# A change to a kernel

A Trainium2 kernel in Tile. Each change is traced through the code before it is run; then its result is given, and at the end why.

## The inputs

From the reference program:

~~~python
D_MODEL = 2048
BATCH = 1
SEQ = 256
DEPTH = 1
CHUNK = 64
HEAD_DIM = 128
MIX_WIDTH = D_MODEL
N_HEADS_FOX = MIX_WIDTH // (2 * HEAD_DIM)
N_HEADS_SB = MIX_WIDTH // (2 * HEAD_DIM)
WIDTH_FOX = N_HEADS_FOX * HEAD_DIM
WIDTH_SB = N_HEADS_SB * HEAD_DIM
IN_COLS = 3 * WIDTH_FOX + N_HEADS_FOX + 3 * WIDTH_SB
D_FF = ((8 * D_MODEL // 3 + 255) // 256) * 256
CONV_WIDTH = 3
Q_BLOCK = 128
EPS = 1e-6
kernel_name = "fox_stickbreak_hybrid_convffn"
_drawn_inputs = setup_inputs
def setup_inputs(seed: int = 0) -> dict:
    key = jax.random.key(seed)
    ks = jax.random.split(key, 14)
    nrm = jax.random.normal
    f32 = jnp.float32
    return {
        "x": nrm(ks[0], (BATCH, SEQ, D_MODEL), f32),
        "attn_norm": 1.0 + 0.02 * nrm(ks[1], (DEPTH, D_MODEL), f32),
        "w_in": nrm(ks[2], (DEPTH, D_MODEL, IN_COLS), f32) * D_MODEL ** -0.5,
        "b_forget": 3.0 + 0.5 * nrm(ks[3], (DEPTH, N_HEADS_FOX), f32),
        "q_norm": 1.0 + 0.02 * nrm(ks[4], (DEPTH, HEAD_DIM), f32),
        "k_norm": 1.0 + 0.02 * nrm(ks[5], (DEPTH, HEAD_DIM), f32),
        "out_norm_fox": 1.0 + 0.02 * nrm(ks[6], (DEPTH, WIDTH_FOX), f32),
        "out_norm_sb": 1.0 + 0.02 * nrm(ks[7], (DEPTH, WIDTH_SB), f32),
        "w_out": nrm(ks[8], (DEPTH, MIX_WIDTH, D_MODEL), f32) * MIX_WIDTH ** -0.5,
        "ffn_norm": 1.0 + 0.02 * nrm(ks[9], (DEPTH, D_MODEL), f32),
        "w_up": nrm(ks[10], (DEPTH, D_MODEL, 2 * D_FF), f32) * D_MODEL ** -0.5,
        "conv_w": nrm(ks[11], (DEPTH, CONV_WIDTH, 2 * D_FF), f32) * CONV_WIDTH ** -0.5,
        "conv_b": 0.02 * nrm(ks[12], (DEPTH, 2 * D_FF), f32),
        "w_down": nrm(ks[13], (DEPTH, D_FF, D_MODEL), f32) * D_FF ** -0.5,
    }
def setup_inputs(seed=0):
    import zlib
    import numpy as np
    out = dict(_drawn_inputs(seed))
    spreads = {}
    factors = {'q_norm': 6.291,
     'k_norm': 5.396,
     'out_norm_fox': 5.074,
     'out_norm_sb': 5.313,
     'ffn_norm': 4.844,
     'conv_b': 5.169}
    for name, (base, spread) in spreads.items():
        noise = np.random.default_rng([zlib.crc32(name.encode()), seed]).standard_normal(out[name].shape)
        drawn = base * np.exp(spread * noise) if base else spread * noise
        out[name] = __import__('jax').numpy.asarray(drawn.astype(out[name].dtype))
    for name, factor in factors.items():
        out[name] = (out[name] * factor).astype(out[name].dtype)
    return out
~~~

## The kernel

This version passes the check below. Lines that stand in the diff are not repeated here, as marked.

~~~python
# ... lines 1 to 5 stand in the diff
from concourse._compat import with_exitstack
F32 = mybir.dt.float32
F32R = mybir.dt.float32r
AF = mybir.ActivationFunctionType
ALU = mybir.AluOpType
AX = mybir.AxisListType
P = 128
D = 2048
S = 256
NT = S // P
KT = D // P
HD = 128
NH = 8
WF = NH * HD
IN_COLS = 6 * WF + NH
# ... lines 21 to 26 stand in the diff
C_ROW = 3 * P
R_A, R_B, R_C, R_01, R_2, R_3, R_H = 0, 1, 2, 3, 4, 5, 6
# ... lines 29 to 37 stand in the diff
    tc: tile.TileContext,
    x: bass.AP,
    attn_norm: bass.AP,
    w_in: bass.AP,
    b_forget: bass.AP,
    q_norm: bass.AP,
    k_norm: bass.AP,
    out_norm_fox: bass.AP,
    out_norm_sb: bass.AP,
    w_out: bass.AP,
    ffn_norm: bass.AP,
    w_up: bass.AP,
    conv_w: bass.AP,
    conv_b: bass.AP,
    w_down: bass.AP,
    cst: bass.AP,
    out: bass.AP,
):
    nc = tc.nc
    act, dve = nc.scalar, nc.vector
    act.preload_act_table_set("natural_log_exp_and_others")
    xf = x.rearrange("b s d -> (b s) d")
    of = out.rearrange("b s d -> (b s) d")
    wi, wo, wu, wd = w_in[0], w_out[0], w_up[0], w_down[0]
    const = ctx.enter_context(tc.tile_pool(name="const", bufs=1))
    wpool = ctx.enter_context(tc.tile_pool(name="wpool", bufs=3))
    big = ctx.enter_context(tc.tile_pool(name="big", bufs=1))
    small = ctx.enter_context(tc.tile_pool(name="small", bufs=4))
    psa = ctx.enter_context(tc.tile_pool(name="psa", bufs=4, space=bass.MemoryType.PSUM))
    psb = ctx.enter_context(tc.tile_pool(name="psb", bufs=2, space=bass.MemoryType.PSUM))
    def f32(t):
        return t.bitcast(F32)
    NC2 = 2 * NFT
    cs = const.tile([P, C_MF], F32, name="cs")
    prow = const.tile([50, P], F32, name="prow")
    crow = const.tile([NC2, 4, P], F32, name="crow")
    bf = const.tile([P, NH], F32, name="bf")
    x2 = big.tile([P, NT, D], F32, name="x2")
    xt = [x2[:, t, :] for t in range(NT)]
# ... lines 77 to 86 stand in the diff
    ones = cs[:, C_ONE : C_ONE + P]
    def row(i):
        return cs[:, C_ROW + i : C_ROW + i + 1]
    def load_parameters(masks):
        r0 = KT
        for src, n in (
            (ffn_norm, KT), (out_norm_fox, NH), (out_norm_sb, NH), (q_norm, 1), (k_norm, 1)
        ):
            nc.sync.dma_start(prow[r0 : r0 + n, :], src[0].rearrange("(n p) -> n p", p=P))
            r0 += n
        nc.sync.dma_start(cs[:, P:], cst[:, P:C_MF])
        nc.sync.dma_start(masks, cst[:, C_MF:])
# ... lines 99 to 117 stand in the diff
    def columns(dst, rows, n):
        pp = psb.tile([P, 512], F32, name="pp", tag="t")
        nc.tensor.transpose(pp[:, :n], rows, ident[:n, :n])
        dve.tensor_copy(dst, pp[:, :n])
    hT = big.tile([P, KT, 2, S], F32R, name="hT")
    def transposed_split(k, g):
        ps = psb.tile([P, 2, S], F32, name="ps_x", tag="t")
        for j in range(2):
            for t in range(NT):
                nc.tensor.transpose(
                    ps[:, j, t * P : (t + 1) * P], xt[t][:, (k + j) * P : (k + j + 1) * P], ident
                )
        for j in range(2):
            i = k + j
            act.activation(hT[:, i, 0, :], ps[:, j, :], AF.Identity, scale=g[:, i : i + 1])
            dve.scalar_tensor_tensor(
                hT[:, i, 1, :], ps[:, j, :], g[:, i : i + 1], f32(hT[:, i, 0, :]),
                op0=ALU.mult, op1=ALU.subtract,
            )
    def sums_of_squares(ss, c):
# ... lines 138 to 232 stand in the diff
            ps = psb.tile([P, 4, P], F32, name="ps_h", tag="t")
            for h in range(4):
                nc.tensor.transpose(ps[:, h, :], rows[:, h * HD : (h + 1) * HD], ident)
            act.activation(dst[:, :, t * P : (t + 1) * P], ps, AF.Identity, scale=scale)
        def fox_rows(acc, dst, g):
            rows = []
            for t in range(NT):
# ... lines 240 to 260 stand in the diff
        def attended(po, h, g, group):
            o = oT[group * NH + h]
            act.activation(o[:, 0, :], po, AF.Identity, scale=g[:, h : h + 1])
            dve.scalar_tensor_tensor(
                o[:, 1, :], po, g[:, h : h + 1], f32(o[:, 0, :]), op0=ALU.mult, op1=ALU.subtract
            )
# ... lines 267 to 310 stand in the diff
                if j == 2:
                    dve.scalar_tensor_tensor(
# ... lines 313 to 352 stand in the diff
            s0, s1 = ps[:, 0, :], ps[:, 1:3, :].rearrange("p a b -> p (a b)")
            nc.tensor.matmul(s0, q[:, :P], k[:, :P], start=True, stop=False)
            nc.tensor.matmul(s1, q[:, P:], k, start=False, stop=False)
            nc.tensor.matmul(s0, identR, maskF, start=False, stop=False)
            nc.tensor.matmul(ps[:, 2, :], identR, maskF, start=False, stop=False)
            nc.tensor.matmul(s0, cL[:, :P], cRh[:, :P], start=False, stop=False)
            nc.tensor.matmul(s1, cL[:, P:], cRh, start=False, stop=True)
            nm = small.tile([P, NT], F32, name="nm", tag="nm")
            dve.tensor_reduce(nm[:, 0:1], s0, axis=AX.X, op=ALU.max, negate=True)
            dve.tensor_reduce(nm[:, 1:2], s1, axis=AX.X, op=ALU.max, negate=True)
            l = small.tile([P, NT], F32, name="l", tag="l")
            pr = tmp.tile([P, 3, P], F32, name="pr", tag="pr")
# ... lines 365 to 370 stand in the diff
            dve.tensor_scalar(p1, p1, rl[:, 1:2], None, op0=ALU.mult)
            yield
            yield
            pt = psb.tile([P, 3, P], F32, name="ps_p", tag="s")
            for i in range(3):
                nc.tensor.transpose(pt[:, i, :], pr[:, i, :], ident)
# ... lines 377 to 414 stand in the diff
            z0, z1 = ps[:, 0:2, :].rearrange("p a b -> p (a b)"), ps[:, 2, :]
            zz = ps.rearrange("p a b -> p (a b)")
            mm = nc.tensor.matmul
            mm(z0, k[:, :P], q, start=True, stop=False)
            mm(z1, k[:, P:], q[:, P:], start=False, stop=False)
            mm(ps[:, 0, :], identR, maskS, start=False, stop=False)
            mm(z1, identR, maskS, start=False, stop=True)
            e = tmp.tile([P, 3 * P], F32, name="e", tag="pr")
# ... lines 423 to 433 stand in the diff
                mm(z0, ntri[:, :P], s[:, : 2 * P], start=False, stop=False, skip_group_check=True)
                mm(ps[:, 1, :], ntri[:, P:], s[:, 2 * P :], start=False, stop=False, skip_group_check=True)
                mm(z1, ntri[:, :P], s[:, 2 * P :], start=False, stop=i == 1, skip_group_check=True)
# ... lines 437 to 541 stand in the diff
    i, j = np.arange(P)[:, None], np.arange(P)[None, :]
    c[:, C_ID : C_ID + P] = i == j
    c[:, C_TRI : C_TRI + P] = i <= j
    c[:, C_ONE : C_ONE + P] = 1.0
    c[:, C_NTRI : C_NTRI + P] = np.where(i >= j, -1.0, 0.0)
    c[:, C_NONE : C_NONE + P] = -1.0
    c[:, C_MF : C_MF + P] = np.where(j > i, BIG, 0.0)
    c[:, C_MS : C_MS + P] = np.where(i >= j, BIG, 0.0)
    p = np.arange(P)
    r = c[:, C_ROW:C_MF]
    r[:, R_A] = p < 8
    r[:, R_B] = (p >= 8) & (p < 16)
    r[:, R_C] = (p >= 16) & (p < 32)
    r[:, R_01] = p < 16
    r[:, R_2] = np.where((p >= 16) & (p < 24), -1.0, 0.0)
    r[:, R_3] = np.where((p >= 24) & (p < 32), -1.0, 0.0)
    for h in range(NH):
        r[:, R_H + h] = (p % NH == h) & (p < 32)
    return c
_INS = [
    "x", "attn_norm", "w_in", "b_forget", "q_norm", "k_norm", "out_norm_fox", "out_norm_sb",
    "w_out", "ffn_norm", "w_up", "conv_w", "conv_b", "w_down",
]
_OUTS = [((1, S, D), "float32")]
def kernel(**inputs):
    import numpy as _np
    import concourse.bacc as _bacc
    import concourse.tile as _tile
    from concourse import mybir as _mybir
    from concourse.bass_utils import run_bass_kernel_spmd as _run
    nc = _bacc.Bacc("TRN2", target_bir_lowering=False, num_devices=1)
    given = {name: _np.ascontiguousarray(inputs[name]) for name in _INS}
    given["cst"] = _constants()
    arrays, args = {}, []
    for name, a in given.items():
        arrays[f"in_{name}_dram"] = a
        args.append(nc.dram_tensor(f"in_{name}_dram", a.shape, _mybir.dt.from_np(a.dtype), kind="ExternalInput").ap())
# ... lines 579 to 585 stand in the diff
    return got[0]
~~~

## The check

Each version is built for the chip and then run in the instruction-level simulator with its race detector on. The run must end, and the outputs must be finite and agree with the reference within bounds. A version can fail by a data race, a semaphore race, a deadlock, NaN or inf, wrong values, a read of memory that it has not written, or a refusal by the build. The simulator fills memory that was never written with NaN and refuses most reads of bytes that still belong to an earlier tile. Tile gives a tile its slot at its first write; tiles of one tag take their slots in the order in which the code first writes them, while other ready work may be reordered; a deadlock over slots is found when the kernel is built.

## Change 1, to the kernel above

~~~diff
--- before.py
+++ after.py
@@ -1,5 +1,6 @@
 from collections import deque
 from contextlib import ExitStack
+from functools import partial
 import concourse.bass as bass
 import concourse.tile as tile
 from concourse import mybir
@@ -21,6 +22,8 @@
 DFF = 5632
 NFT = DFF // P
 EPS = 1e-6
+ET = mybir.EngineType
+MANUAL = {ET.PE, ET.Activation, ET.DVE, ET.SP}
 BIG = -1.0e30
 QSCALE = HD ** -0.5
 C_ID, C_TRI, C_ONE = (P * i for i in range(3))
@@ -29,9 +32,10 @@
 C_MF = C_ROW + R_H + NH
 C_MS, C_NTRI, C_NONE = (C_MF + P * i for i in range(1, 4))
 C_COLS = C_MF + 4 * P
-AHEAD = 200
-WINDOW = 2
-FFN_PARTS = [(0, 16), (16, 32), (32, 44)]
+FFN_PARTS = [(0, 12), (12, 28), (28, 44)]
+HALVES = 4
+WINDOW = 3
+SPACING = 2
 @with_exitstack
 def hybrid_layer(
     ctx: ExitStack,
@@ -77,10 +81,9 @@
     xp = xf.rearrange("(t p) d -> p t d", p=P)
     def load_x(k, n):
         nc.sync.dma_start(x2[:, :, k * P : (k + n) * P], xp[:, :, k * P : (k + n) * P])
-    with tc.high_priority(offset=AHEAD):
-        load_x(0, 2)
-        nc.sync.dma_start(cs[:, :P], cst[:, :P])
-        nc.sync.dma_start(prow[:KT, :], attn_norm[0].rearrange("(n p) -> n p", p=P))
+    load_x(0, 2)
+    nc.sync.dma_start(cs[:, :P], cst[:, :P])
+    nc.sync.dma_start(prow[:KT, :], attn_norm[0].rearrange("(n p) -> n p", p=P))
     ident = cs[:, C_ID : C_ID + P]
     tri = cs[:, C_TRI : C_TRI + P]
     tri_one = cs[:, C_TRI : C_TRI + 2 * P]
@@ -99,19 +102,22 @@
         nc.sync.dma_start(bf, b_forget.to_broadcast([P, NH]))
         nc.sync.dma_start(crow[:, :3, :], conv_w[0].rearrange("w (n p) -> n w p", p=P))
         nc.sync.dma_start(crow[:, 3, :], conv_b[0].rearrange("(n p) -> n p", p=P))
-    def rsqrt(out_, ss, scale, n):
-        a = small.tile([P, n], F32, name="rs_a", tag=f"rs_a{n}")
-        y = small.tile([P, n], F32, name="rs_y", tag=f"rs_y{n}")
-        u = small.tile([P, n], F32, name="rs_u", tag=f"rs_u{n}")
+    def rsqrt(out_, ss, scale, shape):
+        n = shape[-1]
+        a = small.tile(shape, F32, name="rs_a", tag=f"rs_a{n}")
+        y = small.tile(shape, F32, name="rs_y", tag=f"rs_y{n}")
+        u = small.tile(shape, F32, name="rs_u", tag=f"rs_u{n}")
         dve.tensor_scalar(a, ss, scale, EPS, op0=ALU.mult, op1=ALU.add)
         act.activation(y, a, AF.Ln)
         act.activation(y, y, AF.Exp, scale=-0.5)
+        yield
         dve.tensor_tensor(u, a, y, op=ALU.mult)
         dve.tensor_tensor(u, u, y, op=ALU.mult)
         dve.tensor_scalar(u, u, -0.5, 1.5, op0=ALU.mult, op1=ALU.add)
         dve.tensor_tensor(out_, y, u, op=ALU.mult)
     pcol = const.tile([P, 50], F32, name="pcol")
     ga = const.tile([P, KT], F32, name="ga")
+    ccol = const.tile([P, 4, NC2], F32, name="ccol")
     g_ffn = pcol[:, KT : 2 * KT]
     g_fox, g_sb = pcol[:, 2 * KT : 2 * KT + NH], pcol[:, 2 * KT + NH : 2 * KT + 2 * NH]
     g_q, g_k = pcol[:, 48:49], pcol[:, 49:50]
@@ -138,95 +144,205 @@
         for t in range(NT):
             junk = tmp.tile([P, 512], F32, name="junk", tag="raw", bufs=4)
             act.activation(junk, xt[t][:, c * 512 : (c + 1) * 512], AF.Square, accum_out=ss[:, t, c : c + 1])
-    def token_factors(ss, n):
-        rstd = const.tile([P, NT], F32, name=f"rstd{n}")
+    R = {}
+    def token_factors(rstd, ss, n, copies):
         ssum = small.tile([P, NT], F32, name="ssum", tag="ssum")
         dve.tensor_reduce(ssum, ss, axis=AX.X, op=ALU.add)
-        rsqrt(rstd, ssum, 1.0 / D, NT)
+        yield from rsqrt(rstd, ssum, 1.0 / D, [P, NT])
+        yield
         dg = []
         for t in range(NT):
             dg.append(small.tile([P, P], F32, name="dg", tag="dg", bufs=2))
             dve.tensor_scalar(dg[t], ident, rstd[:, t : t + 1], None, op0=ALU.mult)
-        return rstd, dg
-    def in_every_partition(dg, n):
-        R = const.tile([P, S], F32, name=f"R{n}")
+        yield
+        yield
         pr = psb.tile([P, S], F32, name="pr", tag="t")
         for t in range(NT):
             nc.tensor.matmul(pr[:, t * P : (t + 1) * P], ones, dg[t], start=t == 0, stop=t == NT - 1)
-        dve.tensor_copy(R, pr)
-        return R
-    waiting = deque()
+        for i, c in enumerate(copies):
+            R[n, i] = const.tile([P, S], F32, name=f"R{n}{i}")
+            dve.tensor_scalar(R[n, i], pr, c, None, op0=ALU.mult)
+    waiting, active = deque(), []
+    since = SPACING
     def step():
-        for g in list(waiting)[:WINDOW]:
+        nonlocal since
+        since += 1
+        if waiting and len(active) < WINDOW and since >= SPACING:
+            active.append(waiting.popleft())
+            since = 0
+        for g in list(active):
             if next(g, g) is g:
-                waiting.remove(g)
+                active.remove(g)
     def finish():
-        while waiting:
+        while waiting or active:
             step()
-    def weights(src, a, b):
-        raw = wpool.tile([P, 2048], F32, name="w_raw", tag="w_raw")
-        hi = wpool.tile([P, 2048], F32R, name="w_hi", tag="w_hi", bufs=2)
-        lo = wpool.tile([P, 2048], F32R, name="w_lo", tag="w_lo", bufs=2)
-        n = a * b
-        r3 = raw[:, :n].rearrange("p (a b) -> p a b", a=a)
-        with tc.high_priority(offset=AHEAD):
-            nc.sync.dma_start(r3, src)
-            act.copy(hi[:, :n], raw[:, :n])
-            dve.tensor_tensor(lo[:, :n], raw[:, :n], f32(hi[:, :n]), op=ALU.subtract)
-        return (
-            hi[:, :n].rearrange("p (a b) -> p a b", a=a),
-            lo[:, :n].rearrange("p (a b) -> p a b", a=a),
-        )
+    def unfinished():
+        return list(waiting) + active
+    def after(first):
+        while any(g in waiting or g in active for g in first):
+            yield
     def rows_of(w, k0, n, c0, cols):
         return w[k0 * P : (k0 + n) * P, c0 : c0 + cols].rearrange("(k p) c -> p k c", p=P)
-    def token_major(lhs, w, k0, nk, c0, cols, pieces=None, before=None):
-        acc = [psa.tile([P, 512], F32, name=f"acc{t}", tag="acc") for t in range(NT)]
+    plan, n_loaded, n_split = [], 0, 0
+    loaded, split = deque(), deque()
+    def load_piece():
+        nonlocal n_loaded
+        if n_loaded == len(plan):
+            return
+        src, a, b = plan[n_loaded]
+        raw = wpool.tile([P, 2048], F32, name="w_raw", tag="w_raw")
+        raw = raw[:, : a * b].rearrange("p (a b) -> p a b", a=a)
+        nc.sync.dma_start(raw, src)
+        n_loaded += 1
+        h = 4 if b == 2 * P else 2
+        for i in range(0, a, h):
+            loaded.append((raw[:, i : i + h, :], h, b, i + h == a))
+    def split_half():
+        nonlocal n_split
+        if not loaded:
+            return
+        raw, a, b, last = loaded.popleft()
+        hi = wpool.tile([P, 1024], F32R, name="w_hi", tag="w_hi", bufs=HALVES)
+        lo = wpool.tile([P, 1024], F32R, name="w_lo", tag="w_lo", bufs=HALVES)
+        hi = hi[:, : a * b].rearrange("p (a b) -> p a b", a=a)
+        lo = lo[:, : a * b].rearrange("p (a b) -> p a b", a=a)
+        act.copy(hi, raw)
+        dve.tensor_tensor(lo, raw, f32(hi), op=ALU.subtract)
+        n_split += 1
+        split.append((hi, lo))
+        if last:
+            load_piece()
+    tasks, n_used = deque(), 0
+    def token_major(lhs, w, k0, nk, c0, cols, done):
         k = 0
-        for n in pieces or [4] * (nk // 4):
-            if before:
-                before(k, n)
-            hi, lo = weights(rows_of(w, k0 + k, n, c0, cols), n, cols)
+        while k < nk:
+            n = 2 if not plan or len(plan) == 1 else 4
+            plan.append((rows_of(w, k0 + k, n, c0, cols), n, cols))
+            k += n
+        def run():
+            acc = [psa.tile([P, 512], F32, name=f"acc{t}", tag="acc") for t in range(NT)]
+            for k in range(0, nk, 2):
+                hi, lo = yield
+                for t in range(NT):
+                    o = acc[t][:, :cols]
+                    for i in range(2):
+                        lh = lhs(k + i)
+                        lhi = lh[:, 0, t * P : (t + 1) * P]
+                        llo = lh[:, 1, t * P : (t + 1) * P]
+                        nc.tensor.matmul(o, lhi, hi[:, i, :], start=k + i == 0, stop=False)
+                        nc.tensor.matmul(o, lhi, lo[:, i, :], start=False, stop=False)
+                        nc.tensor.matmul(o, llo, hi[:, i, :], start=False, stop=k + i == nk - 1)
+            done(acc)
+            yield
+        tasks.append((run, nk // 2))
+    n_acc = 0
+    def feature_major(w, c0, spare, done):
+        for kh in range(2):
+            plan.append((rows_of(w, 8 * kh, 8, c0, 2 * P), 8, 2 * P))
+        def run():
+            nonlocal n_acc
+            acc = []
+            for j in range(2):
+                pool, tag = (psa, "acc") if n_acc % 3 or not spare else (psb, "s")
+                acc.append(pool.tile([P, 512], F32, name="pu", tag=tag))
+            n_acc += 1
+            for k0 in range(0, KT, 4):
+                hi, lo = yield
+                for i in range(4):
+                    k = k0 + i
+                    for j in range(2):
+                        fs = slice(j * P, (j + 1) * P)
+                        nc.tensor.matmul(
+                            acc[j], hi[:, i, fs], hT[:, k].rearrange("p a b -> p (a b)"),
+                            start=k == 0, stop=False,
+                        )
+                        nc.tensor.matmul(
+                            acc[j][:, S:], lo[:, i, fs], hT[:, k, 0, :], start=False, stop=k == KT - 1
+                        )
+            done(acc)
+            yield
+        tasks.append((run, KT // 4))
+    def run_tasks(count, opening=None):
+        nonlocal n_used
+        for _ in range(count):
+            run, n = tasks.popleft()
+            g = run()
+            next(g)
             for i in range(n):
-                first, last = k + i == 0, k + i == nk - 1
-                lh = lhs(k + i)
-                for t in range(NT):
-                    lhi = lh[:, 0, t * P : (t + 1) * P]
-                    llo = lh[:, 1, t * P : (t + 1) * P]
-                    o = acc[t][:, :cols]
-                    nc.tensor.matmul(o, lhi, hi[:, i, :], start=first, stop=False)
-                    nc.tensor.matmul(o, lhi, lo[:, i, :], start=False, stop=False)
-                    nc.tensor.matmul(o, llo, hi[:, i, :], start=False, stop=last)
-            k += n
-            step()
-        return acc
-    n_acc = 0
-    def feature_major(w, c0, spare):
-        nonlocal n_acc
-        acc = []
+                if opening:
+                    opening(i)
+                g.send(split.popleft())
+                n_used += 1
+                step()
+                if not opening:
+                    for _ in range(2):
+                        if n_split - n_used < HALVES:
+                            split_half()
+            opening = None
+    nu, n_up = 6, 0
+    ups, conv, gT = [], {}, {}
+    def convolved(acc, f0):
+        nonlocal n_up
+        while (2, 0) not in R:
+            yield
+        us = []
         for j in range(2):
-            pool, tag = (psa, "acc") if n_acc % 3 or not spare else (psb, "s")
-            acc.append(pool.tile([P, 512], F32, name="pu", tag=tag))
-        n_acc += 1
-        for kh in range(2):
-            hi, lo = weights(rows_of(w, 8 * kh, 8, c0, 2 * P), 8, 2 * P)
-            for i in range(8):
-                k = 8 * kh + i
-                for j in range(2):
-                    fs = slice(j * P, (j + 1) * P)
-                    nc.tensor.matmul(
-                        acc[j], hi[:, i, fs], hT[:, k].rearrange("p a b -> p (a b)"),
-                        start=k == 0, stop=False,
-                    )
-                    nc.tensor.matmul(
-                        acc[j][:, S:], lo[:, i, fs], hT[:, k, 0, :], start=False, stop=k == KT - 1
-                    )
-            step()
-        return acc
+            us.append(ups[n_up % nu])
+            n_up += 1
+        for j in range(2):
+            t2 = ff.tile([P, S], F32, name="t2", tag="t2")
+            act.copy(t2, acc[j][:, S:])
+            dve.tensor_tensor(t2, acc[j][:, :S], t2, op=ALU.add)
+            dve.tensor_tensor(us[j][:, 2:], t2, R[2, 0], op=ALU.mult)
+        yield
+        for j in range(2):
+            f, u = f0 + j, us[j]
+            a = conv[f] = ff.tile([P, S], F32, name="cv", tag="cv", bufs=6)
+            act.activation(
+                a, u[:, 2:], AF.Identity, scale=ccol[:, 2, f : f + 1], bias=ccol[:, 3, f : f + 1]
+            )
+            for w in range(2):
+                dve.scalar_tensor_tensor(
+                    a, u[:, w : w + S], ccol[:, w, f : f + 1], a, op0=ALU.mult, op1=ALU.add
+                )
+        yield
+    def gates_of(acc, f0):
+        yield from convolved(acc, f0)
+        for f in (f0, f0 + 1):
+            act.activation(conv[f], conv[f], AF.Silu)
+        yield
+    def values_of(acc, f0):
+        yield from convolved(acc, NFT + f0)
+        for f in (f0, f0 + 1):
+            sg, v = conv.pop(f), conv.pop(NFT + f)
+            dve.tensor_tensor(sg, sg, v, op=ALU.mult)
+            g2 = gT[f] = ff.tile([P, 2, S], F32R, name="g2", tag="g2", bufs=24)
+            act.copy(g2[:, 0, :], sg)
+            dve.tensor_tensor(g2[:, 1, :], sg, f32(g2[:, 0, :]), op=ALU.subtract)
+        yield
+    def up_projected(acc, f0, kind):
+        waiting.append(kind(acc, f0))
+    def down_projected(acc, c, last):
+        for t in range(NT):
+            xs = xt[t][:, c * 512 : (c + 1) * 512]
+            dve.tensor_tensor(xs, acc[t], xs, op=ALU.add)
+            if last:
+                nc.sync.dma_start(of[t * P : (t + 1) * P, c * 512 : (c + 1) * 512], xs)
+    def feed_forward():
+        for f_lo, f_hi in FFN_PARTS:
+            for f in range(f_lo, f_hi, 2):
+                feature_major(wu, f * P, True, partial(up_projected, f0=f, kind=gates_of))
+                feature_major(wu, (NFT + f) * P, True, partial(up_projected, f0=f, kind=values_of))
+            for c in range(4):
+                token_major(
+                    lambda k, f=f_lo: gT[f + k], wd, f_lo, f_hi - f_lo, 512 * c, 512,
+                    partial(down_projected, c=c, last=f_hi == NFT),
+                )
     with ExitStack() as actx:
         at = actx.enter_context(tc.tile_pool(name="at", bufs=1))
         tmp = actx.enter_context(tc.tile_pool(name="tmp", bufs=2))
-        def project(c0, cols, **kw):
-            return token_major(lambda k: hT[:, k], wi, 0, KT, c0, cols, **kw)
+        def project(c0, cols, done):
+            token_major(lambda k: hT[:, k], wi, 0, KT, c0, cols, done)
         def scaled(dst, ps, t):
             act.activation(dst, ps, AF.Identity, scale=rstd1[:, t : t + 1])
         def to_heads(dst, rows, t, scale):
@@ -240,21 +356,26 @@
                 raw = tmp.tile([P, 512], F32, name="raw", tag="raw", bufs=4)
                 scaled(raw, acc[t], t)
                 rows.append(raw)
-            for t in range(NT):
-                raw = rows[t]
-                r3 = raw.rearrange("p (h d) -> p h d", h=4)
-                sq = tmp.tile([P, 512], F32, name="sq", tag="raw", bufs=4)
-                dve.tensor_tensor(sq, raw, raw, op=ALU.mult)
-                ss = small.tile([P, 4], F32, name="ss", tag="ss")
-                dve.tensor_reduce(ss, sq.rearrange("p (h d) -> p h d", h=4), axis=AX.X, op=ALU.add)
-                r = small.tile([P, 4], F32, name="r", tag="r")
-                rsqrt(r, ss, 1.0 / HD, 4)
-                dve.tensor_tensor(r3, r3, r.unsqueeze(2).to_broadcast([P, 4, HD]), op=ALU.mult)
-            yield
-            yield
-            for t in range(NT):
-                to_heads(dst, rows[t], t, g)
+            def rest():
+                ss = small.tile([P, NT, 4], F32, name="ss", tag="ss")
+                for t in range(NT):
+                    sq = tmp.tile([P, 512], F32, name="sq", tag="raw", bufs=4)
+                    dve.tensor_tensor(sq, rows[t], rows[t], op=ALU.mult)
+                    dve.tensor_reduce(ss[:, t, :], sq.rearrange("p (h d) -> p h d", h=4), axis=AX.X, op=ALU.add)
+                    yield
+                r = small.tile([P, NT, 4], F32, name="r", tag="r")
+                yield from rsqrt(r, ss, 1.0 / HD, [P, NT, 4])
+                for t in range(NT):
+                    r3 = rows[t].rearrange("p (h d) -> p h d", h=4)
+                    dve.tensor_tensor(
+                        r3, r3, r[:, t, :].unsqueeze(2).to_broadcast([P, 4, HD]), op=ALU.mult
+                    )
                 yield
+                yield
+                for t in range(NT):
+                    to_heads(dst, rows[t], t, g)
+                    yield
+            waiting.append(rest())
         oT = [at.tile([P, 2, S], F32R, name=f"oT{h}") for h in range(2 * NH - 4)]
         oT += [hT[:, KT - 4 + i] for i in range(4)]
         ssq = [at.tile([P, S], F32, name=f"ssq{i}") for i in range(2)]
@@ -267,44 +388,61 @@
             if h == 0:
                 act.activation(ssq[group], po, AF.Square)
             else:
-                sq = tmp.tile([P, S], F32, name="osq", tag="t1", bufs=3)
+                sq = tmp.tile([P, S], F32, name="osq", tag="t1", bufs=4)
                 act.activation(sq, po, AF.Square)
                 dve.tensor_tensor(ssq[group], ssq[group], sq, op=ALU.add)
-        def opening(k, n):
-            if k % 4 and k > 2:
-                return
-            n = 2 if k < 4 else 4
-            with tc.high_priority(offset=AHEAD):
-                if k == 0:
-                    columns(ga, prow[:KT, :], KT)
-                else:
-                    load_x(k, n)
-                for j in range(k, k + n, 2):
-                    transposed_split(j, ga)
-        acc_q0 = project(0, 512, pieces=(2,) * 8, before=opening)
+        ss1 = const.tile([P, NT, 4], F32, name="ss1")
+        rstd1 = const.tile([P, NT], F32, name="rstd1")
         masks = tmp.tile([P, 4 * P], F32, name="masks", tag="raw", bufs=4)
-        load_parameters(masks)
-        ss1 = const.tile([P, NT, 4], F32, name="ss1")
-        for c in range(4):
-            sums_of_squares(ss1, c)
-        rstd1, dg1 = token_factors(ss1, 1)
-        columns(pcol, prow, 50)
         identR = at.tile([P, P], F32R, name="identR")
         masksR = at.tile([P, 4 * P], F32R, name="masksR")
-        dve.tensor_copy(identR, ident)
-        dve.tensor_copy(masksR, masks)
         maskF, maskS, ntri = masksR[:, :P], masksR[:, P : 2 * P], masksR[:, 2 * P :]
         gq = const.tile([P, 1], F32, name="gq")
-        dve.tensor_scalar(gq, g_q, QSCALE, None, op0=ALU.mult)
+        def opening(i):
+            if i == 0:
+                columns(ga, prow[:KT, :], KT)
+                load_piece()
+                load_x(2, 2)
+                load_piece()
+                load_x(4, 4)
+                load_piece()
+                load_x(8, 4)
+                transposed_split(0, ga)
+                split_half()
+                load_x(12, 4)
+            if i < KT // 2 - 1:
+                transposed_split(2 * i + 2, ga)
+            split_half()
+            if i % 2 and i > 1:
+                sums_of_squares(ss1, i // 2 - 1)
+            if i == 5:
+                load_parameters(masks)
+            if i == KT // 2 - 1:
+                sums_of_squares(ss1, 3)
+        def parameter_columns():
+            dve.tensor_copy(identR, ident)
+            dve.tensor_copy(masksR, masks)
+            columns(pcol, prow, 50)
+            dve.tensor_scalar(gq, g_q, QSCALE, None, op0=ALU.mult)
+            yield
+            for i in range(4):
+                columns(ccol[:, i, :], crow[:, i, :], NC2)
+                yield
         def heads_tile(name):
             return at.tile([P, 4, S], F32, name=name, tag="qk", bufs=4)
-        qT0 = heads_tile("qA0")
-        waiting.append(fox_rows(acc_q0, qT0, gq))
-        step()
+        heads = {}
+        def first_queries(acc):
+            g = token_factors(rstd1, ss1, 1, (1.0, QSCALE))
+            next(g)
+            next(g)
+            waiting.append(g)
+            waiting.append(parameter_columns())
+            heads["qA0"] = heads_tile("qA0")
+            fox_rows(acc, heads["qA0"], gq)
+        project(0, 512, first_queries)
         vA = at.tile([P, NT, WF], F32, name="vA")
         lf = at.tile([P, NT, NH], F32, name="lf")
-        for j in range(3):
-            acc = project(2 * WF + 344 * j, 344)
+        def values(acc, j):
             n = 344 if j < 2 else 336
             for t in range(NT):
                 scaled(vA[:, t, 344 * j : 344 * j + n], acc[t][:, :n], t)
@@ -313,40 +451,56 @@
                         lf[:, t, :], acc[t][:, 336:344], rstd1[:, t : t + 1], bf,
                         op0=ALU.mult, op1=ALU.add,
                     )
-        chi = at.tile([P, S], F32R, name="chi")
+            if j == 2:
+                waiting.append(gates())
+        for j in range(3):
+            project(2 * WF + 344 * j, 344, partial(values, j=j))
         cL = at.tile([P, S], F32R, name="cL")
         cR = at.tile([P, S], F32, name="cR")
         def gates():
-            la = tmp.tile([P, NT, NH], F32, name="la", tag="la")
+            la = tmp.tile([P, NT, NH], F32, name="la", tag="la", bufs=1)
             act.activation(la, lf, AF.Abs)
             act.activation(la, la, AF.Exp, scale=-1.0)
             act.activation(la, la, AF.Ln, bias=1.0)
+            yield
             dve.scalar_tensor_tensor(lf, lf, 0.0, la, op0=ALU.min, op1=ALU.subtract)
-            lrep = tmp.tile([P, NT, 16, NH], F32, name="lrep", tag="t1", bufs=3)
+            lrep = tmp.tile([P, NT, 16, NH], F32, name="lrep", tag="t1", bufs=4)
             for t in range(NT):
                 dve.tensor_copy(lrep[:, t], lf[:, t, :].unsqueeze(1).to_broadcast([P, 16, NH]))
+            yield
             yield
             pc = psb.tile([P, 512], F32, name="pc", tag="t")
             l0 = lrep[:, 0].rearrange("p a b -> p (a b)")
             l1 = lrep[:, 1].rearrange("p a b -> p (a b)")
             nc.tensor.matmul(pc[:, :S], l0, tri_one, start=True, stop=False)
             nc.tensor.matmul(pc[:, P:S], l1, tri, start=False, stop=True)
-            clo = tmp.tile([P, S], F32, name="clo", tag="t1", bufs=3)
+            chi = tmp.tile([P, S], F32R, name="chi", tag="t1", bufs=4)
             act.copy(chi, pc[:, :S])
+            yield
+            clo = tmp.tile([P, S], F32, name="clo", tag="t1", bufs=4)
             dve.tensor_tensor(clo, pc[:, :S], f32(chi), op=ALU.subtract)
-            ct = tmp.tile([P, S], F32, name="ct", tag="t1", bufs=3)
-            dve.tensor_scalar(ct, clo, row(R_B), row(R_C), op0=ALU.mult, op1=ALU.add)
-            dve.scalar_tensor_tensor(cL, f32(chi), row(R_A), ct, op0=ALU.mult, op1=ALU.add)
-            ct2 = tmp.tile([P, S], F32, name="ct2", tag="t1", bufs=3)
-            dve.tensor_scalar(ct2, clo, row(R_3), row(R_01), op0=ALU.mult, op1=ALU.add)
-            dve.scalar_tensor_tensor(cR, f32(chi), row(R_2), ct2, op0=ALU.mult, op1=ALU.add)
-        waiting.append(gates())
-        step()
+            ct = tmp.tile([P, S], F32, name="ct", tag="t1", bufs=4)
+            for dst, b, c, a in ((cL, R_B, R_C, R_A), (cR, R_3, R_01, R_2)):
+                dve.tensor_scalar(ct, clo, row(b), row(c), op0=ALU.mult, op1=ALU.add)
+                dve.scalar_tensor_tensor(dst, f32(chi), row(a), ct, op0=ALU.mult, op1=ALU.add)
+            yield
+        rg = [const.tile([P, NT], F32, name=f"rg{i}") for i in range(2)]
+        def group_factor(group, first):
+            yield from after(first)
+            yield
+            yield
+            pg = psb.tile([P, NT], F32, name="pg", tag="t")
+            for t in range(NT):
+                nc.tensor.matmul(
+                    pg[:, t : t + 1], ssq[group][:, t * P : (t + 1) * P], ones[:, 0:1],
+                    start=t == 0, stop=t == NT - 1,
+                )
+            yield from rsqrt(rg[group], pg, 1.0 / WF, [P, NT])
         def fox_head(h, qT, kT, first):
-            while any(g in waiting for g in first):
-                yield
+            yield from after(first)
             cRh = tmp.tile([P, S], F32R, name="cRh", tag="cRh")
             dve.tensor_scalar(cRh, cR, row(R_H + h), None, op0=ALU.mult)
+            yield
             yield
             ps = psb.tile([P, 3, P], F32, name="ps_s", tag="s")
             q, k = qT[:, h % 4, :], kT[:, h % 4, :]
@@ -365,6 +519,7 @@
             p0, p1 = pr[:, 0, :], pr[:, 1:3, :].rearrange("p a b -> p (a b)")
             act.activation(p0, s0, AF.Exp, bias=nm[:, 0:1], accum_out=l[:, 0:1])
             act.activation(p1, s1, AF.Exp, bias=nm[:, 1:2], accum_out=l[:, 1:2])
+            yield
             rl = small.tile([P, NT], F32, name="rl", tag="rl")
             dve.reciprocal(rl, l)
             dve.tensor_scalar(p0, p0, rl[:, 0:1], None, op0=ALU.mult)
@@ -377,38 +532,38 @@
             pT = tmp.tile([P, 3, P], F32, name="pT", tag="pT")
             act.copy(pT, pt)
             yield
+            yield
             po = psb.tile([P, S], F32, name="ps_o", tag="t")
             hs = slice(h * HD, (h + 1) * HD)
             nc.tensor.matmul(po, vA[:, 0, hs], pT[:, 0:2, :].rearrange("p a b -> p (a b)"), start=True, stop=False)
             nc.tensor.matmul(po[:, P:], vA[:, 1, hs], pT[:, 2, :], start=False, stop=True)
             attended(po, h, g_fox, 0)
-        for half in range(2):
+            yield
+        def fox_keys(acc, half):
+            heads[f"kA{half}"] = heads_tile(f"kA{half}")
+            fox_rows(acc, heads[f"kA{half}"], g_k)
+            first = unfinished()
+            for h in range(4 * half, 4 * half + 4):
+                waiting.append(fox_head(h, heads[f"qA{half}"], heads[f"kA{half}"], first))
             if half:
-                qT = heads_tile("qA1")
-                waiting.append(fox_rows(project(512, 512), qT, gq))
-                step()
-            else:
-                qT = qT0
-            kT = heads_tile(f"kA{half}")
-            waiting.append(fox_rows(project(WF + 512 * half, 512), kT, g_k))
-            step()
-            first = list(waiting)
-            for h in range(4 * half, 4 * half + 4):
-                waiting.append(fox_head(h, qT, kT, first))
+                waiting.append(group_factor(0, unfinished()))
+        def fox_queries(acc):
+            heads["qA1"] = heads_tile("qA1")
+            fox_rows(acc, heads["qA1"], gq)
+        project(WF, 512, partial(fox_keys, half=0))
+        project(512, 512, fox_queries)
+        project(WF + 512, 512, partial(fox_keys, half=1))
         B0 = 3 * WF + NH
-        R1 = in_every_partition(dg1, 1)
-        R1q = const.tile([P, S], F32, name="R1q")
-        dve.tensor_scalar(R1q, R1, QSCALE, None, op0=ALU.mult)
-        def sb_heads(c0, scale, name):
-            dst = heads_tile(name)
-            for i in range(0, 4, 2):
-                acc = feature_major(wi, c0 + i * P, False)
-                for j in range(2):
-                    t2 = tmp.tile([P, S], F32, name="t2", tag="t1", bufs=3)
-                    act.copy(t2, acc[j][:, S:])
-                    dve.tensor_tensor(t2, acc[j][:, :S], t2, op=ALU.add)
-                    dve.tensor_tensor(dst[:, i + j, :], t2, scale, op=ALU.mult)
-            return dst
+        def summed(acc, dst, factor):
+            for j in range(2):
+                t2 = tmp.tile([P, S], F32, name="t2", tag="t1", bufs=4)
+                act.copy(t2, acc[j][:, S:])
+                dve.tensor_tensor(t2, acc[j][:, :S], t2, op=ALU.add)
+                dve.tensor_tensor(dst[:, j, :], t2, R[1, factor], op=ALU.mult)
+        def sb_pair(acc, name, i, factor):
+            if i == 0:
+                heads[name] = heads_tile(name)
+            summed(acc, heads[name][:, i : i + 2, :], factor)
         def sb_head(h, qT, kT, v):
             q, k = qT[:, h % 4, :], kT[:, h % 4, :]
             ps = psb.tile([P, 3, P], F32, name="ps_z", tag="s")
@@ -423,11 +578,13 @@
             act.activation(e, zz, AF.Abs)
             act.activation(e, e, AF.Exp, scale=-1.0)
             act.activation(e, e, AF.Ln, bias=1.0)
+            yield
             sp = tmp.tile([P, 3 * P], F32, name="sp", tag="sp", bufs=1)
             dve.scalar_tensor_tensor(sp, zz, 0.0, e, op0=ALU.max, op1=ALU.add)
             sps = tmp.tile([P, 2, 3 * P], F32R, name="sps", tag="sps")
             act.copy(sps[:, 0, :], sp)
             dve.tensor_tensor(sps[:, 1, :], sp, f32(sps[:, 0, :]), op=ALU.subtract)
+            yield
             yield
             for i in range(2):
                 s = sps[:, i, :]
@@ -437,105 +594,62 @@
             w = tmp.tile([P, 3, P], F32, name="w", tag="pT")
             act.activation(w, ps, AF.Exp)
             yield
+            yield
             po = psb.tile([P, S], F32, name="ps_o", tag="t")
             hs = slice((h % 4) * HD, (h % 4 + 1) * HD)
             mm(po, v[:, 0, hs], w[:, 0:2, :].rearrange("p a b -> p (a b)"), start=True, stop=False)
             mm(po[:, P:], v[:, 1, hs], w[:, 2, :], start=False, stop=True)
             attended(po, h, g_sb, 1)
-        for half in range(2):
-            qT = sb_heads(B0 + 512 * half, R1q, f"qB{half}")
-            kT = sb_heads(B0 + WF + 512 * half, R1, f"kB{half}")
+            yield
+        def sb_values(acc, half):
             v = at.tile([P, NT, 512], F32, name=f"vB{half}", tag="vB", bufs=1)
-            acc = project(B0 + 2 * WF + 512 * half, 512)
             for t in range(NT):
                 scaled(v[:, t, :], acc[t], t)
             for h in range(4 * half, 4 * half + 4):
-                waiting.append(sb_head(h, qT, kT, v))
+                waiting.append(sb_head(h, heads[f"qB{half}"], heads[f"kB{half}"], v))
+        for half in range(2):
+            for name, c0, factor in (("qB", B0, 1), ("kB", B0 + WF, 0)):
+                for i in (0, 2):
+                    feature_major(
+                        wi, c0 + 512 * half + i * P, False,
+                        partial(sb_pair, name=f"{name}{half}", i=i, factor=factor),
+                    )
+            project(B0 + 2 * WF + 512 * half, 512, partial(sb_values, half=half))
         ss2 = const.tile([P, NT, 4], F32, name="ss2")
+        rstd2 = const.tile([P, NT], F32, name="rstd2")
         def next_rows(c):
+            yield
             for k in range(4 * c, 4 * c + 4, 2):
                 transposed_split(k, g_ffn)
-            yield
-        for group in range(2):
-            rg = const.tile([P, NT], F32, name=f"rg{group}")
-            if group == 1:
-                finish()
-            for c in range(4):
-                acc = token_major(lambda k: oT[group * NH + k], wo, group * NH, NH, 512 * c, 512)
-                if c == 0:
-                    pg = psb.tile([P, NT], F32, name="pg", tag="t")
-                    for t in range(NT):
-                        nc.tensor.matmul(
-                            pg[:, t : t + 1], ssq[group][:, t * P : (t + 1) * P], ones[:, 0:1],
-                            start=t == 0, stop=t == NT - 1,
-                        )
-                    rsqrt(rg, pg, 1.0 / WF, NT)
-                for t in range(NT):
-                    xs = xt[t][:, c * 512 : (c + 1) * 512]
-                    dve.scalar_tensor_tensor(
-                        xs, acc[t], rg[:, t : t + 1], xs, op0=ALU.mult, op1=ALU.add
-                    )
-                if group == 1:
-                    sums_of_squares(ss2, c)
-                    waiting.append(next_rows(c))
-    rstd2, dg2 = token_factors(ss2, 2)
-    ccol = const.tile([P, 4, NC2], F32, name="ccol")
-    R = None
-    def convolution_parameters():
-        for i in range(4):
-            pc = psb.tile([P, 512], F32, name="pcc", tag="t")
-            nc.tensor.transpose(pc[:, :NC2], crow[:, i, :], ident[:NC2, :NC2])
-            dve.tensor_copy(ccol[:, i, :], pc[:, :NC2])
-    ff = ctx.enter_context(tc.tile_pool(name="ff", bufs=2))
-    nu = 6
-    up = [ff.tile([P, 2 + S], F32, name=f"up{i}") for i in range(nu)]
-    for u in up:
-        dve.memset(u[:, 0:2], 0.0)
-    n_up = 0
-    def convolved(ps, f):
-        nonlocal n_up
-        u = up[n_up % nu]
-        n_up += 1
-        t2 = ff.tile([P, S], F32, name="t2", tag="t2", bufs=3)
-        act.copy(t2, ps[:, S:])
-        dve.tensor_tensor(t2, ps[:, :S], t2, op=ALU.add)
-        dve.tensor_tensor(u[:, 2:], t2, R, op=ALU.mult)
-        a = ff.tile([P, S], F32, name="cv", tag="cv", bufs=6)
-        act.activation(
-            a, u[:, 2:], AF.Identity, scale=ccol[:, 2, f : f + 1], bias=ccol[:, 3, f : f + 1]
-        )
-        for w in range(2):
-            dve.scalar_tensor_tensor(
-                a, u[:, w : w + S], ccol[:, w, f : f + 1], a, op0=ALU.mult, op1=ALU.add
-            )
-        return a
-    def up_pair(f0):
-        nonlocal R
-        acc = feature_major(wu, f0 * P, True)
-        if R is None:
-            R = in_every_partition(dg2, 2)
-            convolution_parameters()
-        return [convolved(acc[j], f0 + j) for j in range(2)]
-    gT = {}
-    for n_part, (f_lo, f_hi) in enumerate(FFN_PARTS):
-        for f in range(f_lo, f_hi, 2):
-            gate = up_pair(f)
-            val = up_pair(NFT + f)
-            for j in range(2):
-                sg = ff.tile([P, S], F32, name="sg", tag="sg")
-                act.activation(sg, gate[j], AF.Silu)
-                dve.tensor_tensor(sg, sg, val[j], op=ALU.mult)
-                g2 = ff.tile([P, 2, S], F32R, name="g2", tag="g2", bufs=24)
-                act.copy(g2[:, 0, :], sg)
-                dve.tensor_tensor(g2[:, 1, :], sg, f32(g2[:, 0, :]), op=ALU.subtract)
-                gT[f + j] = g2
-        for c in range(4):
-            acc = token_major(lambda k: gT[f_lo + k], wd, f_lo, f_hi - f_lo, 512 * c, 512)
+                yield
+        def projected(acc, c, group):
             for t in range(NT):
                 xs = xt[t][:, c * 512 : (c + 1) * 512]
-                dve.tensor_tensor(xs, acc[t], xs, op=ALU.add)
-                if n_part == len(FFN_PARTS) - 1:
-                    nc.sync.dma_start(of[t * P : (t + 1) * P, c * 512 : (c + 1) * 512], xs)
+                dve.scalar_tensor_tensor(
+                    xs, acc[t], rg[group][:, t : t + 1], xs, op0=ALU.mult, op1=ALU.add
+                )
+            if group == 1:
+                waiting.append(next_rows(c))
+                sums_of_squares(ss2, c)
+                if c == 3:
+                    waiting.append(token_factors(rstd2, ss2, 2, (1.0,)))
+            elif c == 3:
+                waiting.append(group_factor(1, unfinished()))
+                finish()
+        for group in range(2):
+            for c in range(4):
+                token_major(
+                    lambda k, g=group: oT[g * NH + k], wo, group * NH, NH, 512 * c, 512,
+                    partial(projected, c=c, group=group),
+                )
+        n = len(tasks)
+        feed_forward()
+        run_tasks(n, opening)
+    ff = ctx.enter_context(tc.tile_pool(name="ff", bufs=2))
+    ups += [ff.tile([P, 2 + S], F32, name=f"up{i}") for i in range(nu)]
+    for u in ups:
+        dve.memset(u[:, 0:2], 0.0)
+    run_tasks(len(tasks))
 def _constants():
     import numpy as np
     c = np.zeros((P, C_COLS), np.float32)
@@ -579,7 +693,7 @@
     for i, (shape, dtype) in enumerate(_OUTS):
         dt = _mybir.dt.from_np(_np.dtype(dtype))
         args.append(nc.dram_tensor(f"out_{i}_dram", shape, dt, kind="ExternalOutput").ap())
-    with _tile.TileContext(nc) as tc:
+    with _tile.TileContext(nc) as tc, tc.manual_schedule(engines=MANUAL):
         hybrid_layer(tc, *args)
     r = _run(nc, [arrays], core_ids=[0])
     got = tuple(r.results[0][f"out_{i}_dram"] for i in range(len(_OUTS)))
~~~

### Trace

1. Hunks in order.
- Header: imports `partial`, adds `ET`, `MANUAL`; sets `FFN_PARTS` (0,12),(12,28),(28,44), `HALVES = 4`, `WINDOW = 3`, `SPACING = 2`.
- The first loads lose their priority block.
- `rsqrt` takes a shape and yields once; `ccol` moves to the top.
- `token_factors` becomes a generator that fills `R`; `step` gains `active`, `SPACING`.
- `weights` becomes `load_piece`/`split_half` (tags `w_raw`, `w_hi`, `w_lo`); `token_major` and `feature_major` become queued tasks; the feed-forward is rewritten (`cv`, `t2`, `g2`, `ups`).
- `fox_rows`: the `raw` tiles are written at once and the rest is a queued generator `rest` (tag `raw`, bufs=4).
- `opening`, `parameter_columns`, `gates` (`t1`, bufs=4), `group_factor`, `fox_head`, `sb_head` and the output projection are re-queued.
- Host: `tc.manual_schedule(engines=MANUAL)` for PE, Activation, DVE and SP.

2. Weight halves. The first task plans pieces of 2,2,4,4,4 rows of K: 1+1+2+2+2 = 8 halves, and `tasks.append((run, nk // 2))` takes 8. A feature piece has a=8, b=256, h=4: 2 halves each, 4 in all, matching `KT // 4`. A half holds at most 2·512 or 4·256 = 1024 elements, the tile width. In `opening`, i=0 splits two and uses one, so one half stays ahead; afterwards the queue grows to 4 under `n_split - n_used < HALVES`. `load_piece` follows the copies that free its `w_raw` slot. Nothing starves.

3. hT in the opening. Trip i reads k=2i, 2i+1; `transposed_split(2 * i + 2, ga)` ran on the trip before, and k=14 is written at i=6 after `load_x(12, 4)`. Closed.

4. `rstd1` before use. `first_queries` calls `next(g)` twice: the first ends at the `yield` in `rsqrt`, the second runs `dve.tensor_tensor(out_, y, u, op=ALU.mult)`. `fox_rows` scales after that. Closed.

5. `masks` lives in tag `raw`. It is written at i=5 and read in `parameter_columns`; the four junk tiles and two raws after it need only the three remaining slots in turn, if a slot is any free one, which is how the pool allocates. Not a failure.

6. Does `raw` hold out later? The step count is needed. Number the step after the first project's `done` t0. Waiting: token_factors, parameter_columns, the first queries' `rest`. They start at t0, t2, t4; the last ends at t11. The three value tasks take 8 steps each: t1–8, t9–16, t17–24. `gates` starts at t24 and ends at t29.

7. Task `project(WF, 512, partial(fox_keys, half=0))` covers t25–32. Its `done` comes just before step t32 and appends `rest` of kA0 and four `fox_head`s whose `first` is that `rest`. `rest` takes: t32 sq0, t33 sq1, t34 to the `rsqrt` yield, t35 multiply, t36 second yield, t37 and t38 `to_heads`, t39 end. Heads 0 and 1 enter `active` at t34 and t36 and spin in `after(first)`. With `WINDOW = 3` the list is full until `rest` is removed in t39, after that step's admission test.

8. Task `project(512, 512, fox_queries)` covers t33–40. Just before t40 it calls `fox_rows`, which writes two `raw` tiles for qA1 and does `waiting.append(rest())`. The queue is then head 2, head 3, `rest` of qA1. Step t40 admits head 2, so `active` holds three heads again.

9. When do they leave? A head's calls are: cRh; second yield; scores and exp; normalise; second yield; `pt` and `pT`; second yield; `po` and `attended`; end. That is nine. Heads 0 and 1 make their first at t39, in the same pass that removes `rest`, so they end at t47, after that step's admission test. Head 2 ends at t48. No place opens for `rest` of qA1 before t48, and head 3 precedes it.

10. Task `project(WF + 512, 512, partial(fox_keys, half=1))` covers t41–48. Its `done` comes before step t48 and calls `fox_rows` at once, which writes two more tiles:
`raw = tmp.tile([P, 512], F32, name="raw", tag="raw", bufs=4)`.
The kA0 raws were read for the last time at t38, so four slots are free for qA1's two and kA1's two. All four are now taken.

11. Step t48 admits head 3; t50 admits `rest` of qA1. Its first instruction writes
`sq = tmp.tile([P, 512], F32, name="sq", tag="raw", bufs=4)`,
a fifth tile of the tag. Who can free a slot? qA1's raws are read last by `to_heads(dst, rows[t], t, g)`, which follows `r`, which follows `ss`, which is reduced from both `sq` tiles. kA1's raws are freed only by kA1's own `rest`, which writes its own `sq` later in the same tag. Every holder waits on this `sq`, and it waits on them.

12. Could reordering rescue it? Tiles of a tag are first written in code order, and kA1's raws come before qA1's `sq`. DVE and Activation also follow the code's order under `MANUAL`. So `sq` cannot slip into a slot before kA1's raws. The older form wrote two raws and both `sq` tiles inside one generator call; the split into `fox_rows` and `rest` allows two sets of rows to be outstanding with none squared.

13. Shorter holds met before this: `cRh`, `pr` and `pT` have two buffers (pool default) for three heads. At t42 head 2's `pr` waits on head 0's transposes at t44; PE needs only halves already split (three remain after the trip at t42), so PE reaches them and the wait clears. At t45 `pT` waits for `po` at t46 likewise. These stalls end.

14. Later places, briefly. `next_rows(3)` enters at the last output-projection step and writes hT 12–15 within the next two steps, before the first up-projection reads them on its fourth trip. `g2` needs at most 16 of 24 slots live while earlier parts are already consumed in code. `R[2, 0]` is awaited by `while (2, 0) not in R`. No second fault appears there.

15. Weighing. The slot cycle in tag `raw` is fixed by Python's trace order and does not depend on timing: four raws held, a fifth tile needed to free any. It should be met when slots are assigned, at build, before any value is computed. No earlier refusal was found. The remaining doubt is a miscount of the steps, but head 3 stands ahead of `rest` with a full window, so a step either way leaves the finding. The forecast is a deadlock over slots.

Verdict before the run: it deadlocks (chance of passing: 5 in 100).

### Result

The version deadlocked.

~~~text
DeadlockException: Deadlock detected!
Tile sq_1529 (needed by I-1530, InstTensorTensor from kernel.py::363) is waiting for a slot of tag 'raw' of pool 'tmp' (bufs=4); all of that tag's slots are held by raw_1225, raw_1227, raw_1464, raw_1466.
Tile w_raw_1536 (needed by I-1537, InstDMACopy from kernel.py::195) is waiting for a slot of tag 'w_raw' (without tag= or offset=, a tile's tag is its name) of pool 'wpool' (bufs=3); all of that tag's slots are held by w_raw_1371, w_raw_1425, w_raw_1474.
If the tiles on a line above must be live at the same time, raise bufs= for their tag or give some of them another tag.
  line 696, in kernel: with _tile.TileContext(nc) as tc, tc.manual_schedule(engines=MANUAL):
~~~

## Trying a fix

Step 11 found it: sq_1529 is qA1's first `sq`, raw_1225 and raw_1227 are qA1's rows, raw_1464 and raw_1466 kA1's. w_raw_1536 waits behind the same block. `sq` can leave tag `raw`; tag `sps`, idle during these rests, needs no added space.

~~~diff
--- before.py
+++ after.py
@@ -360,5 +360,5 @@
                 ss = small.tile([P, NT, 4], F32, name="ss", tag="ss")
                 for t in range(NT):
-                    sq = tmp.tile([P, 512], F32, name="sq", tag="raw", bufs=4)
+                    sq = tmp.tile([P, 512], F32, name="sq", tag="sps")
                     dve.tensor_tensor(sq, rows[t], rows[t], op=ALU.mult)
                     dve.tensor_reduce(ss[:, t, :], sq.rearrange("p (h d) -> p h d", h=4), axis=AX.X, op=ALU.add)
~~~

The four `raw` slots now serve both waiting row sets, and each `sq` dies at its reduction. An `sps` slot holds 768 elements, so 512 fit, and `sb_head` writes that tag only after both rests end. No pool grows and the step order stays. The remaining risk is a later stall or wrong value that the deadlock hid; a count of `qk`, `s`, `cv` and `g2` lifetimes showed none. Chance of passing: 80 in 100.

The patched version passed the check.

The run confirms that moving `sq` out of tag `raw` ends the deadlock and that no second fault which the check finds stood behind it; the patched version was not run on a chip. The patch cures the fault for the check and takes back no part of the change. It gives `sq` no tag of its own: `sq` and `sps` now share two slots, so a schedule that overlapped them could stall. A tag of its own for `sq` would serve too, for more space.

## Why change 1 failed

The rule that decides the case is the code's `bufs=4`, which the message reports, together with Tile's first-write slot order, which the check states: when the scratch tile that must be written before its inputs can be released shares their tag, one slot has to be left for it.

Before the change `sq` also used tag `raw`, but one generator call wrote the rows and their squares together, so no second pair of rows came between.

On a chip. The build stops while the instructions are being ordered, so no program exists and nothing reaches a chip.

The trace in hindsight. The forecast was right. Steps 10 and 11 decided it, and the count of steps 7 to 9 holds: the `qA1` `rest` enters at t50, after the `kA1` rows at t48. Step 12's "follow the code's order under `MANUAL`" rests on a call that no printed text describes; it is not needed, because the first-write order within the tag suffices. The result settles step 15's doubt about a miscount. The failing build stopped before the places of step 14 were tested; the patched version passed with them unchanged, which agrees with that step and with step 13's view that its stalls end.

To carry over. When a generator is split so that its input tiles are written at once and its scratch tiles of the same tag are written from a queue, count how many input sets can be outstanding before the first scratch write, and compare inputs plus scratch with `bufs`.
